# A change to a kernel

A Trainium2 kernel in raw Bass. Each change is traced through the code before it is run; then its result is given, and at the end why.

## The inputs

From the reference program:

~~~python
D_MODEL = 1024
BATCH = 1
SEQ = 1024
DEPTH = 1
CHUNK = 64
LEFT_CHUNKS = 8
BAND = LEFT_CHUNKS + 1
CONV_WIDTH = D_MODEL // 2
CONV_GROUP = 64
CONV_GROUPS = CONV_WIDTH // CONV_GROUP
CONV_K = 3
HEAD_DIM = 64
N_HEADS = (D_MODEL - CONV_WIDTH) // HEAD_DIM
ATTN_WIDTH = N_HEADS * HEAD_DIM
MIX_WIDTH = CONV_WIDTH + ATTN_WIDTH
IN_COLS = 3 * CONV_WIDTH + 3 * ATTN_WIDTH
REL_CLIP = 128
REL_TABLE = (CHUNK - 1) + REL_CLIP + 1
D_FF = 4 * D_MODEL
EPS = 1e-6
NEG_INF = -1e30
kernel_name = "hybrid_conv_chunkattn_block"
_drawn_inputs = setup_inputs
def setup_inputs(seed: int = 0) -> dict:
    key = jax.random.key(seed)
    ks = jax.random.split(key, 16)
    f32 = jnp.float32
    nrm = lambda k, shp, sc: jax.random.normal(k, shp, f32) * sc
    gain = lambda k, shp: 1.0 + 0.01 * jax.random.normal(k, shp, f32)
    return {
        "x": jax.random.normal(ks[0], (BATCH, SEQ, D_MODEL), f32),
        "norm_mix_g": gain(ks[1], (DEPTH, D_MODEL)),
        "w_in": nrm(ks[2], (DEPTH, D_MODEL, IN_COLS), D_MODEL ** -0.5),
        "conv_w": nrm(ks[3], (DEPTH, CONV_K, CONV_WIDTH), CONV_K ** -0.5),
        "conv_b": nrm(ks[4], (DEPTH, CONV_WIDTH), 0.01),
        "q_norm_g": gain(ks[5], (DEPTH, HEAD_DIM)),
        "k_norm_g": gain(ks[6], (DEPTH, HEAD_DIM)),
        "rel_bias": nrm(ks[7], (DEPTH, N_HEADS, REL_TABLE), 0.1),
        "conv_out_g": gain(ks[8], (DEPTH, CONV_WIDTH)),
        "attn_out_g": gain(ks[9], (DEPTH, ATTN_WIDTH)),
        "w_out": nrm(ks[10], (DEPTH, MIX_WIDTH, D_MODEL), MIX_WIDTH ** -0.5),
        "norm_mlp_g": gain(ks[11], (DEPTH, D_MODEL)),
        "w_mlp_in": nrm(ks[12], (DEPTH, D_MODEL, D_FF), D_MODEL ** -0.5),
        "w_mlp_out": nrm(ks[13], (DEPTH, D_FF, D_MODEL), D_FF ** -0.5),
    }
def setup_inputs(seed=0):
    import zlib
    import numpy as np
    out = dict(_drawn_inputs(seed))
    spreads = {}
    factors = {'norm_mix_g': 3.826,
     'conv_b': 64.0,
     'q_norm_g': 8.0,
     'k_norm_g': 8.0,
     'conv_out_g': 58.037,
     'attn_out_g': 56.689,
     'norm_mlp_g': 36.648,
     'rel_bias': 5.814}
    for name, (base, spread) in spreads.items():
        noise = np.random.default_rng([zlib.crc32(name.encode()), seed]).standard_normal(out[name].shape)
        drawn = base * np.exp(spread * noise) if base else spread * noise
        out[name] = __import__('jax').numpy.asarray(drawn.astype(out[name].dtype))
    for name, factor in factors.items():
        out[name] = (out[name] * factor).astype(out[name].dtype)
    return out
~~~

## The kernel

This version passes the check below. Parts that the changes do not touch are left out, as marked.

~~~python
import concourse.bass as bass
from concourse import mybir
from contextlib import ExitStack
F32 = mybir.dt.float32
F32R = mybir.dt.float32r
ALU = mybir.AluOpType
ACT = mybir.ActivationFunctionType
AX = mybir.AxisListType
P = 128
SEQ = 1024
DM = 1024
FF = 4 * DM
CHUNK = 64
LEFT = 8
CW = DM // 2
HD = 64
NHEAD = CW // HD
NTAB = 192
CLIP = 128
EPS = 1e-6
NEG = -1e30
NT = SEQ // P
KD = DM // P
HALF = 512
NH2 = SEQ // HALF
NPAIR = CW // P
PAIR = P // HD
MAXB = LEFT * CHUNK // P + 1
BANDW = MAXB * P
UNITS = NT * PAIR
FT = 4
NFB = FF // (FT * P)
REVW = BANDW + P - 1
VARY = BANDW - 2 * P
SKEW = REVW - VARY
PASSES = ((0, 0), (0, 1), (1, 0))
HI, LO = 0, 1
CBASE = {"q": 3 * CW, "k": 4 * CW, "v": 5 * CW, "C": CW, "H": 2 * CW, "B": 0}
ORDER = ("q", "k", "v", "C", "H", "B")
NW = len(ORDER)
NSLOT = 3
def build(nc, x, norm_mix_g, w_in, conv_w, conv_b, q_norm_g, k_norm_g, rel_bias,
          conv_out_g, attn_out_g, w_out, norm_mlp_g, w_mlp_in, w_mlp_out, out):
    ctx = ExitStack()
    with ctx:
        BASE = 16512
        KB = 1024
        RA, RB, RC, RD, RE = (BASE + KB * o for o in (0, 64, 96, 128, 192))
        def plan(at):
            cur = [at]
            def put(name, shape, dt):
                size = 4
                for n in shape[1:]:
                    size *= n
                t = nc.alloc_sbuf_tensor_at(name, list(shape), dt, offset=cur[0])
                cur[0] += (size + 31) // 32 * 32
                return t
            return put, cur
        actT = nc.alloc_sbuf_tensor_at("actT", [P, 2, KD, SEQ], F32R, offset=RA)
        xin = nc.alloc_sbuf_tensor_at("xin", [P, NT, DM], F32, offset=RB)
        ymix = nc.alloc_sbuf_tensor_at("ymix", [P, NT, KD, P], F32, offset=RB)
        put, top = plan(RB)
        w1 = put("w1", [P, 2, 2, KD, P], F32R)
        relu = put("relu", [P, 2, HALF], F32)
        hsq = put("hsq", [P, 2, HALF], F32)
        assert top[0] <= RC
        h = nc.alloc_sbuf_tensor_at("h", [P, NT, DM], F32, offset=RC)
        put, top = plan(RC)
        qT = put("qT", [P, 2, SEQ], F32R)
        zs = put("zs", [P, 3, HALF], F32)
        sq = put("sq", [P, 3, HALF], F32)
        cs = put("cs", [P, HALF], F32)
        ub = put("ub", [P, HALF + 2], F32)
        on = put("on", [P, 2, HALF], F32)
        osq_at = top[0]
        osq = put("osq", [P, HALF], F32)
        assert top[0] <= RD
        vT = nc.alloc_sbuf_tensor_at("vT", [P, HALF], F32, offset=osq_at)
        wo = nc.alloc_sbuf_tensor_at("wo", [P, KD, 2, DM], F32R, offset=RD)
        hid = nc.alloc_sbuf_tensor_at("hid", [P, 2, FT, SEQ], F32R, offset=RD)
        w2 = nc.alloc_sbuf_tensor_at("w2", [P, 2, FT, DM], F32R, offset=RD + 32 * KB)
        put, top = plan(RD)
        wsl = put("wsl", [P, NSLOT, 2, KD, P], F32R)
        WO_EARLY = NSLOT
        kT = put("kT", [P, 2, SEQ], F32R)
        V = put("V", [P, NT, PAIR, 2, HD], F32R)
        bias = put("bias", [P, PAIR, BANDW], F32)
        prob = put("prob", [P, 2, BANDW], F32)
        pT = put("pT", [P, 2, BANDW], F32R)
        sqh = put("sqh", [P, 2, HALF], F32R)
        sql = put("sql", [P, 2, HALF], F32R)
        uT = put("uT", [P, 2, P], F32)
        assert top[0] <= RE
        woraw = nc.alloc_sbuf_tensor_at("woraw", [P, 2 * KD, SEQ], F32, offset=RA)
        junk = nc.alloc_sbuf_tensor_at("junk", [P, DM], F32, offset=RD + 52 * KB)
        rb = nc.alloc_sbuf_tensor_at("rb", [NHEAD, NTAB], F32, offset=RD + 57 * KB)
        rev = nc.alloc_sbuf_tensor_at("rev", [NHEAD, REVW], F32, offset=RD + 58 * KB)
        put, top = plan(RE)
        raw = put("raw", [P, 2, KD * P], F32)
        gB = put("gB", [P, DM], F32)
        ident = put("ident", [P, P], F32)
        ones = put("ones", [P, P], F32R)
        prm_all = put("prm_all", [P, 6, NPAIR], F32)
        prm = put("prm", [P, 6], F32)
        gqk = put("gqk", [P, 2], F32)
        eps = put("eps", [P, 1], F32)
        ssx = put("ssx", [P, NT], F32)
        sdx = put("sdx", [P, NT], F32)
        rsx = put("rsx", [P, NT], F32)
        negm = put("negm", [P, UNITS], F32)
        esum = put("esum", [P, UNITS], F32)
        orl = put("orl", [P, 8], F32)
        oss = put("oss", [P, 8], F32)
        osd = put("osd", [P, 8], F32)
        ors = put("ors", [P, 8], F32)
        assert top[0] <= nc.sbuf_usable_end
        def col(t):
            c = (t + NT // 2) % NT * P
            return slice(c, c + P)
        W0, W1_, W2_, CB, CG, AG = range(6)
        PJ = ctx.enter_context(nc.psum_tensor("PJ", [P, 2, HALF], F32))
        SC = ctx.enter_context(nc.psum_tensor("SC", [P, 2 * HALF], F32))
        PT = ctx.enter_context(nc.psum_tensor("PT", [P, 2 * HALF], F32))
        OB = ctx.enter_context(nc.psum_tensor("OB", [P, HALF], F32))
        SS = ctx.enter_context(nc.psum_tensor("SS", [P, HALF], F32))
        UP, UQ = OB[:, 0:2 * P].rearrange("p (b c) -> p b c", b=2), OB[:, 2 * P:4 * P]
        MM2BANK = [SC[:, 0:HALF], SC[:, HALF:2 * HALF], PT[:, 0:HALF], PT[:, HALF:2 * HALF], OB[:, :], SS[:, :]]
        revd = nc.dram_tensor("revd", [NHEAD, REVW], F32, kind="Internal").ap()
        skewd = nc.dram_tensor("skewd", [NHEAD, P, SKEW], F32, kind="Internal").ap()
        names = """
        x_in g_in prm_in rel_in rev_out skew_out bias_in x_again g_again out_written
        consts act_warm passed mask_set masks_ok prm_g rev_built
        ssx_done sdx_done rsx_done xs_done tr_done xhi_done xlo_done junk_done
        whi_done w_ready proj_done ones_done vt_done sc_done pt_done pv_done us_done uq_done oq_done ot_done
        prm_ready halo_done sql_done rs_done zn_done rsc_done znc_done qklo_done vlo_done u_done t1_done t2_done t3_done y_done
        sm_done ptlo_done rl_done osc_done osq_done oss_done ors_done on_done
        zs_done sq_done sqh_done hi_done vcopy_done cs_done vhi_done exp_done pthi_done ss_read osd_done
        wohi_done wo_ready woq_ready ymhi_done ym_ready mix_done hadd_done
        mm1_done mm2_done relu_done hsq_done hhi_done hlo_done acc_done
        """.split()
        s = {n: ctx.enter_context(nc.semaphore(n)) for n in names}
        PRIMED = 3
        def wait_alone(eng, sem, value):
            eng.wait_ge(sem, value)
            eng.sem_inc(s["passed"], 1)
        x_in = [ctx.enter_context(nc.semaphore(f"x_in{i}")) for i in range(NT)]
        raw_in = [ctx.enter_context(nc.semaphore(f"raw_in{i}")) for i in range(2)]
        wor_in = [ctx.enter_context(nc.semaphore(f"wor_in{i}")) for i in range(KD)]
        xr_in = [ctx.enter_context(nc.semaphore(f"xr_in{i}")) for i in range(NT)]
        x_t = x[0].rearrange("(t p) d -> p t d", p=P)
        out_t = out[0].rearrange("(t p) d -> p t d", p=P)
        w_in_t = w_in[0].rearrange("(k p) c -> p k c", p=P)
        w1_t = w_mlp_in[0].rearrange("(k p) f -> p k f", p=P)
        raw_k = raw[:, :, :].rearrange("p r (k c) -> p r k c", c=P)
        N_B = NPAIR * NW
        POOL_WO = (0, 1, 2, 4, 6)
        VEC_WO = (3, 5, 7)
        RAW_B = N_B // 2
        G = 2 * NW
        D_ORDER = (("w1", 0), ("w1", 1), ("w2", 0), ("w2", 1), ("w1", 2), ("w2", 2), ("w1", 3), ("w2", 3))
        ND = len(D_ORDER)
        block = ctx.enter_context(nc.Block())
        @block.sync
        def _(sp):
            def load_in(it, w, more=0):
                cols = bass.ds(it * P + (CBASE[ORDER[w]] + more * P), P)
                sp.dma_start(raw_k[:, w % 2], w_in_t[:, :, cols]).then_inc(raw_in[w % 2], 16)
            for t in range(NT):
                sp.dma_start(xin[:, t, :], x_t[:, t, :]).then_inc(x_in[t], 16)
                if t == 0:
                    sp.dma_start(gB[:, :], bass.AP(norm_mix_g.tensor, 0, [[0, P], [1, DM]])).then_inc(s["g_in"], 16)
                if t in (1, 3):
                    load_in(0, t // 2)
            for i, g in enumerate((q_norm_g, k_norm_g)):
                for r in range(PAIR):
                    sp.dma_start(gqk[r * HD:(r + 1) * HD, i:i + 1], g.rearrange("o d -> d o"),
                                 allow_slow_non_contiguous=True).then_inc(s["prm_in"], 16)
            for j, g in ((W0, conv_w[0, 0]), (W1_, conv_w[0, 1]), (W2_, conv_w[0, 2]), (CB, conv_b[0]),
                         (CG, conv_out_g[0]), (AG, attn_out_g[0])):
                sp.dma_start(prm_all[:, j, :], g.rearrange("(i p) -> p i", p=P),
                             allow_slow_non_contiguous=True).then_inc(s["prm_in"], 16)
            sp.wait_ge(s["rev_built"], 3)
            sp.dma_start(revd, rev[:, :]).then_inc(s["rev_out"], 16)
            with sp.Fori(1, NPAIR) as nxt:
                for w in range(2, NW + 2):
                    sp.wait_ge(s["w_ready"], nxt * NW + (w - 1 - NW))
# ... lines 187 to 194 left out
            def load_mlp(b, j, more=0):
                kind, f = D_ORDER[j]
                f += more * FT
                if kind == "w1":
                    sp.dma_start(raw_k[:, j % 2], w1_t[:, :, bass.ds(b * (FT * P) + f * P, P)]).then_inc(raw_in[j % 2], 16)
                else:
                    sp.dma_start(raw[:, j % 2, :], w_mlp_out[0, bass.ds(b * (FT * P) + f * P, P), :]).then_inc(raw_in[j % 2], 16)
            for j in range(2):
                sp.wait_ge(s["w_ready"], N_B - 1 + j)
                load_mlp(0, j)
            for t in range(NT):
                if t == 0:
                    sp.wait_ge(s["sc_done"], NPAIR * UNITS)
                if t == 2:
                    sp.wait_ge(s["qklo_done"], NPAIR * 4)
                if t == 3:
                    sp.wait_ge(s["mix_done"], 1)
                sp.dma_start(h[:, t, :], x_t[:, t, :]).then_inc(xr_in[t], 16)
            sp.dma_start(gB[:, :], bass.AP(norm_mlp_g.tensor, 0, [[0, P], [1, DM]])).then_inc(s["g_again"], 16)
            with sp.Fori(2, NFB + 1) as nxt:
                for j in range(2, ND + 2):
                    sp.wait_ge(s["w_ready"], nxt * ND + (N_B + j - 1 - 2 * ND))
                    load_mlp(nxt, j % ND, -2 if j < ND else -1)
            for j in range(2, ND):
                sp.wait_ge(s["w_ready"], N_B + (NFB - 1) * ND + j - 1)
                load_mlp(NFB - 1, j)
            for t in range(NT):
                sp.wait_ge(s["acc_done"], (NFB - 1) * 2 * NT + 2 * (t + 1))
                sp.dma_start(out_t[:, t, :], h[:, t, :]).then_inc(s["out_written"], 16)
            sp.wait_ge(s["out_written"], 16 * NT)
        @block.gpsimd
        def _(pool):
            nc.gpsimd.memset(ident[:, :], 0.0).then_inc(s["consts"], 1)
            pool.wait_ge(s["consts"], 1)
            nc.gpsimd.affine_select(out=ident[:, :], in_=ident[:, :], compare_op=ALU.not_equal, fill=1.0, base=0,
                                    pattern=[[-1, P]], channel_multiplier=1).then_inc(s["consts"], 1)
            with pool.Fori(0, NPAIR) as it:
                for w in range(NW):
                    sl = w % NSLOT
                    pool.wait_ge(raw_in[w % 2], it * (NW // 2 * 16) + 16 * (w // 2 + 1))
                    wait_alone(pool, s["proj_done"], it * G + (PRIMED + (w + 1 if w >= NSLOT else w - 2)))
                    nc.gpsimd.tensor_copy(wsl[:, sl, HI], raw_k[:, w % 2]).then_inc(s["whi_done"], 1)
                    pool.wait_ge(s["whi_done"], it * NW + (w + 1))
                    nc.gpsimd.tensor_tensor(wsl[:, sl, LO], raw_k[:, w % 2], wsl[:, sl, HI].bitcast(F32),
                                            ALU.subtract).then_inc(s["w_ready"], 1)
            for k in POOL_WO:
                pool.wait_ge(s["wohi_done"], k + 1)
                nc.gpsimd.tensor_tensor(wo[:, k, LO, :].rearrange("p (a c) -> p a c", a=2), woraw[:, 2 * k:2 * k + 2, 0:HALF],
                                        wo[:, k, HI, :].rearrange("p (a c) -> p a c", a=2).bitcast(F32), ALU.subtract
                                        ).then_inc(s["woq_ready"], 1)
            pool.wait_ge(s["tr_done"], NT + NT // 2)
            with pool.Fori(0, NFB) as b:
                for j, (kind, f) in enumerate(D_ORDER):
                    pool.wait_ge(raw_in[j % 2], b * (ND // 2 * 16) + 16 * (RAW_B + j // 2 + 1))
                    if kind == "w1":
                        wait_alone(pool, s["mm1_done"], b * (2 * FT) + (PRIMED + 2 * f - 2))
                        hi, lo, src = w1[:, f % 2, HI], w1[:, f % 2, LO], raw_k[:, j % 2]
                    else:
                        wait_alone(pool, s["mm2_done"], b * (2 * NT) + 1)
                        hi, lo, src = w2[:, HI, f], w2[:, LO, f], raw[:, j % 2, :]
                    nc.gpsimd.tensor_copy(hi, src).then_inc(s["whi_done"], 1)
                    pool.wait_ge(s["whi_done"], b * ND + (N_B + j + 1))
                    nc.gpsimd.tensor_tensor(lo, src, hi.bitcast(F32), ALU.subtract).then_inc(s["w_ready"], 1)
        GROUPS = (("q", 0), ("k", 0), ("v", 0), ("q", 1), ("k", 1), ("v", 1),
                  ("C", 0), ("H", 0), ("B", 0), ("C", 1), ("H", 1), ("B", 1))
        QKGROUP = (0, 1, 3, 4)
        TURN = (-1, 0, 2, 3, 4, 6)
        OTURN = (5, 9)
        LAST_OTURN = 7
        NLEAD = 4
        REST = (G - NLEAD) * 3 * KD
        FILL = (15,) * 12 + (12,) * 4
        FILL_LAST = (14,) * 12 + (12, 12, 0, 0)
        def half(n):
            return slice(n * HALF, (n + 1) * HALF)
        def zbuf(n):
            return n % 2 if n < 4 else 2
        def keys(u):
            return min(u // 2 + 1, MAXB)
        def score_at(u):
            return P if keys(u) == MAXB else 0
        @block.scalar
        def _(act):
            act.sem_inc(s["ss_read"], 2)
            act.dma_start(rb[:, :], rel_bias[0]).then_inc(s["rel_in"], 16)
            act.wait_ge(s["masks_ok"], 3)
            act.activation(osd[:, 0:1], eps[:, 0:1], ACT.Sqrt).then_inc(s["act_warm"], 1)
            def x_stats(t):
                act.wait_ge(x_in[t], 16)
                if t:
                    act.wait_ge(s["ssx_done"], t)
                act.activation(junk[:, :], xin[:, t, :], ACT.Square, accum_out=ssx[:, t:t + 1]).then_inc(s["ssx_done"], 1)
                act.wait_ge(s["ssx_done"], t + 1)
                act.activation(sdx[:, t:t + 1], ssx[:, t:t + 1], ACT.Sqrt, bias=eps[:, 0:1],
                               scale=1.0 / DM).then_inc(s["sdx_done"], 1)
            def x_hi(t):
                act.wait_ge(s["tr_done"], t + 1)
                act.activation(actT[:, HI, :, t * P:(t + 1) * P],
                               (SC, PT)[t % 2][:, :].rearrange("p (k c) -> p k c", c=P), ACT.Copy).then_inc(s["xhi_done"], 1)
            for t in range(NT):
                x_stats(t)
                if t >= 2:
                    x_hi(t - 2)
            def squares(it, n, src):
                act.activation(sq[:, zbuf(n)], src, ACT.Square).then_inc(s["sq_done"], 1)
                act.activation(sqh[:, n % 2], src, ACT.Square).then_inc(s["sqh_done"], 1)
            def take(it, n):
                if n >= 2:
                    act.wait_ge(s["qklo_done"], it * 4 + (n - 1))
                g = QKGROUP[n]
                act.wait_ge(s["proj_done"], it * G + (PRIMED + g + 1))
                act.activation(zs[:, n % 2], PJ[:, g % 2], ACT.Copy).then_inc(s["zs_done"], 1)
                squares(it, n, PJ[:, g % 2])
            def deviation(it, n):
                act.wait_ge(s["ones_done"], it * 6 + (n + 1))
                act.activation(sq[:, zbuf(n)], SS[:, :], ACT.Sqrt, bias=eps[:, 0:1], scale=1.0 / HD).then_inc(s["ss_read"], 1)
            def qk_hi(it, n):
                act.wait_ge(s["zn_done"], it * 4 + (n + 1))
                act.activation((qT, kT)[n % 2][:, HI, half(n // 2)], zs[:, n % 2], ACT.Copy).then_inc(s["hi_done"], 1)
            def v_copy(it, n):
                g = 2 + 3 * n
                act.wait_ge(s["proj_done"], it * G + (PRIMED + g + 1))
                act.activation(vT[:, :], PJ[:, g % 2], ACT.Copy).then_inc(s["vcopy_done"], 1)
            def v_hi(it, n):
                act.wait_ge(s["vt_done"], it * 2 + (n + 1))
                act.activation(V[:, 4 * n:4 * n + 4, :, HI],
                               PT[:, HALF:SEQ].rearrange("p (t a d) -> p t a d", t=4, a=PAIR), ACT.Copy
                               ).then_inc(s["vhi_done"], 1)
            def c_copy(it, n):
                g = 6 + 3 * n
                act.wait_ge(s["proj_done"], it * G + (PRIMED + g + 1))
                if n:
                    act.wait_ge(s["u_done"], it * 2 + 1)
                act.activation(cs[:, :], PJ[:, g % 2], ACT.Copy).then_inc(s["cs_done"], 1)
            def exps(it, u):
                L = P * keys(u)
                act.wait_ge(s["sm_done"], it * UNITS + (u + 1))
                act.activation(prob[:, u % 2, 0:L], prob[:, u % 2, 0:L], ACT.Exp, bias=negm[:, u:u + 1], scale=-1.0,
                               accum_out=esum[:, u:u + 1]).then_inc(s["exp_done"], 1)
            def pt_hi(it, u):
                L = P * keys(u)
                act.wait_ge(s["pt_done"], it * UNITS + (u + 1))
                act.activation(pT[:, HI, 0:L], PT[:, 0:L], ACT.Copy).then_inc(s["pthi_done"], 1)
            def o_dev(it, g):
                act.wait_ge(s["oss_done"], it * 2 + (g + 1))
                act.activation(osd[:, :], oss[:, :], ACT.Sqrt, bias=eps[:, 0:1], scale=1.0 / HD).then_inc(s["osd_done"], 1)
            def o_store(it, g):
                act.wait_ge(s["ot_done"], it * 2 + (g + 1))
                act.activation(ymix[:, 4 * g:4 * g + 4, bass.ds(it + NPAIR, 1), :].rearrange("p t o c -> p t (o c)"),
                               SS[:, :].rearrange("p (t c) -> p t c", c=P), ACT.Copy,
                               scale=prm[:, AG:AG + 1]).then_inc(s["ss_read"], 1)
            def bias_load(it):
                for lo, hi, c0 in ((0, HD, 0), (HD, P, CHUNK)):
                    c1 = BANDW - CHUNK if lo == 0 else BANDW
                    act.dma_start(bias[lo:hi, :, c0:VARY],
                                  bass.AP(revd.tensor, it * (PAIR * REVW), [[0, hi - lo], [REVW, PAIR], [1, VARY - c0]])
                                  ).then_inc(s["bias_in"], 16)
                    act.dma_start(bias[lo:hi, :, VARY:c1],
                                  bass.AP(skewd.tensor, it * (PAIR * P * SKEW) + (lo * (SKEW - 1) + P - 1),
                                          [[SKEW - 1, hi - lo], [P * SKEW, PAIR], [1, c1 - VARY]])
                                  ).then_inc(s["bias_in"], 16)
            def ym_hi(t):
                act.activation(actT[:, HI, :, col(t)], ymix[:, t], ACT.Copy).then_inc(s["ymhi_done"], 1)
            def wo_hi(k):
                act.wait_ge(wor_in[k], 16)
                act.activation(wo[:, k, HI, :].rearrange("p (a c) -> p a c", a=2), woraw[:, 2 * k:2 * k + 2, 0:HALF], ACT.Copy
                               ).then_inc(s["wohi_done"], 1)
            def iteration(it, last):
                exps(it, 0)
                for u in range(UNITS):
                    if u + 1 < UNITS:
                        exps(it, u + 1)
                    pt_hi(it, u)
                    if u == 0:
                        take(it, 2)
                    if u == 1:
                        deviation(it, 2)
                    if u == 2:
                        take(it, 3)
                    if u == 3:
                        qk_hi(it, 2)
                        v_copy(it, 1)
                    if u == 4:
                        deviation(it, 3)
                        v_hi(it, 1)
                    if u == 5:
                        c_copy(it, 0)
                    if u == 6:
                        qk_hi(it, 3)
                    if u == 9:
                        act.wait_ge(s["y_done"], it * 2 + 1)
                        squares(it, 4, zs[:, 2])
                    if u == 10:
                        o_dev(it, 0)
                        c_copy(it, 1)
                    if u == 11:
                        deviation(it, 4)
                    if u == 12:
                        o_store(it, 0)
                    if u == 13 and last:
                        act.wait_ge(s["proj_done"], PRIMED + NPAIR * G)
                        act.wait_ge(s["ss_read"], it * 8 + (OTURN[0] + 3))
                        act.wait_ge(s["znc_done"], it * 2 + 1)
                        ym_hi(0)
                        wo_hi(0)
                    if u == 13:
                        act.wait_ge(s["y_done"], it * 2 + 2)
                        squares(it, 5, zs[:, 2])
                    if u == 14 and not last:
                        take(it + 1, 0)
                        deviation(it, 5)
                    if u == 14 and last:
                        ym_hi(1)
                        wo_hi(1)
                if not last:
                    deviation(it + 1, 0)
                    take(it + 1, 1)
                    bias_load(it + 1)
                    qk_hi(it + 1, 0)
                    deviation(it + 1, 1)
                    o_dev(it, 1)
                    v_copy(it + 1, 0)
                    qk_hi(it + 1, 1)
                    v_hi(it + 1, 0)
                    o_store(it, 1)
                else:
                    wo_hi(2)
                    deviation(it, 5)
                    act.wait_ge(s["pv_done"], NPAIR * UNITS)
                    wo_hi(3)
                    wo_hi(4)
                    o_dev(it, 1)
                    for k in range(5, KD):
                        wo_hi(k)
                    o_store(it, 1)
                    act.wait_ge(s["znc_done"], 2 * NPAIR)
                    act.activation(osd[:, 0:1], eps[:, 0:1], ACT.Copy).then_inc(s["mix_done"], 1)
                    ym_hi(2)
                    ym_hi(3)
            act.wait_ge(s["rev_out"], 16)
            act.dma_start(skewd, bass.AP(revd.tensor, VARY, [[REVW, NHEAD], [0, P], [1, SKEW]])).then_inc(s["skew_out"], 16)
            take(0, 0)
            x_hi(NT - 2)
            x_hi(NT - 1)
            take(0, 1)
            deviation(0, 0)
            qk_hi(0, 0)
            deviation(0, 1)
            v_copy(0, 0)
            act.wait_ge(s["skew_out"], 16)
            bias_load(0)
            v_hi(0, 0)
            qk_hi(0, 1)
            with act.Fori(0, NPAIR - 1) as it:
                iteration(it, False)
            iteration(NPAIR - 1, True)
            def hn_hi(t):
                act.wait_ge(s["tr_done"], NT + t + 1)
                act.activation(actT[:, HI, :, col(t)],
                               (PT, SC)[t % 2][:, :].rearrange("p (k c) -> p k c", c=P), ACT.Copy).then_inc(s["xhi_done"], 1)
            for t in range(NT):
                act.wait_ge(s["hadd_done"], 2 * t + 2)
                act.wait_ge(s["ym_ready"], t + 1)
                act.activation(ymix[:, t].rearrange("p k c -> p (k c)"), h[:, t, :], ACT.Square,
                               accum_out=ssx[:, t:t + 1]).then_inc(s["ssx_done"], 1)
                act.wait_ge(s["ssx_done"], NT + t + 1)
                act.activation(sdx[:, t:t + 1], ssx[:, t:t + 1], ACT.Sqrt, bias=eps[:, 0:1],
                               scale=1.0 / DM).then_inc(s["sdx_done"], 1)
                if t + 4 < NT:
                    ym_hi(t + 4)
                if t >= 1:
                    hn_hi(t - 1)
            hn_hi(NT - 1)
            with act.Fori(0, NFB) as b:
                def h_relu(g):
                    act.wait_ge(s["mm1_done"], b * (2 * FT) + (PRIMED + g + 1))
                    act.activation(relu[:, g % 2], PJ[:, g % 2], ACT.Relu).then_inc(s["relu_done"], 1)
                def h_hi(g):
                    act.wait_ge(s["hsq_done"], b * (2 * FT) + (g + 1))
                    act.activation(hid[:, HI, g // 2, half(1 - g % 2)], hsq[:, g % 2], ACT.Copy
                                   ).then_inc(s["hhi_done"], 1)
                for g in range(2 * FT):
                    h_relu(g)
                    h_hi(g)
        @block.vector
        def _(dve):
            vec = nc.vector
            vec.memset(eps[:, :], EPS).then_inc(s["masks_ok"], 1)
            vec.memset(bias[0:HD, :, BANDW - CHUNK:BANDW], NEG).then_inc(s["masks_ok"], 1)
            vec.memset(bias[HD:P, :, 0:CHUNK], NEG).then_inc(s["masks_ok"], 1)
            vec.memset(ones[:, :].bitcast(F32), 0.0).then_inc(s["mask_set"], 1)
            dve.wait_ge(s["mask_set"], 1)
# ... lines 487 to 494 left out
            def x_scale(t):
                dve.wait_ge(s["sdx_done"], t + 1)
                vec.reciprocal(rsx[:, t:t + 1], sdx[:, t:t + 1]).then_inc(s["rsx_done"], 1)
                dve.wait_ge(s["rsx_done"], t + 1)
                vec.scalar_tensor_tensor(xin[:, t, :], xin[:, t, :], rsx[:, t:t + 1], gB[:, :],
                                         ALU.mult, ALU.mult).then_inc(s["xs_done"], 1)
            def lo_part(t, cols, banks=(SC, PT)):
                vec.tensor_tensor(actT[:, LO, :, cols], banks[t % 2][:, :].rearrange("p (k c) -> p k c", c=P),
                                  actT[:, HI, :, cols].bitcast(F32), ALU.subtract).then_inc(s["xlo_done"], 1)
# ... lines 504 to 509 left out
            def squares_lo(it, n):
                dve.wait_ge(s["sqh_done"], it * 6 + (n + 1))
                vec.tensor_tensor(sql[:, n % 2], sq[:, zbuf(n)], sqh[:, n % 2].bitcast(F32), ALU.subtract
                                  ).then_inc(s["sql_done"], 1)
            def inverse(it, n, part=None, extra=0):
                b = zbuf(n)
                c = slice(0, HALF) if part is None else slice(part * (HALF // 2), (part + 1) * (HALF // 2))
                if part != 1:
                    dve.wait_ge(s["ss_read"], it * 8 + (TURN[n] + 3 + extra))
                op = vec.reciprocal(sq[:, b, c], sq[:, b, c])
                if part != 0:
                    op.then_inc(s["rs_done" if n < 4 else "rsc_done"], 1)
            def qk_scale(it, n):
                dve.wait_ge(s["rs_done"], it * 4 + (n + 1))
                vec.scalar_tensor_tensor(zs[:, n % 2], zs[:, n % 2], gqk[:, n % 2:n % 2 + 1], sq[:, n % 2],
                                         ALU.mult, ALU.mult).then_inc(s["zn_done"], 1)
            def qk_lo(it, n):
                dst = (qT, kT)[n % 2]
                dve.wait_ge(s["hi_done"], it * 4 + (n + 1))
                vec.tensor_tensor(dst[:, LO, half(n // 2)], zs[:, n % 2], dst[:, HI, half(n // 2)].bitcast(F32),
                                  ALU.subtract).then_inc(s["qklo_done"], 1)
            def conv_gate(it, n):
                g = 7 + 3 * n
                dve.wait_ge(s["proj_done"], it * G + (PRIMED + g + 1))
                dve.wait_ge(s["cs_done"], it * 2 + (n + 1))
                dve.wait_ge(s["halo_done"], it * 2 + (n + 1))
                vec.tensor_tensor(ub[:, 2:HALF + 2], PJ[:, g % 2], cs[:, :], ALU.mult).then_inc(s["u_done"], 1)
# ... lines 537 to 556 left out
            def conv_out(it, n):
                g = 8 + 3 * n
                dve.wait_ge(s["proj_done"], it * G + (PRIMED + g + 1))
                vec.tensor_tensor(zs[:, 2], PJ[:, g % 2], zs[:, 2], ALU.mult).then_inc(s["y_done"], 1)
            def conv_scale(it, n):
                dve.wait_ge(s["rsc_done"], it * 2 + (n + 1))
                vec.scalar_tensor_tensor(ymix[:, 4 * n:4 * n + 4, bass.ds(it, 1), :].rearrange("p t o c -> p t (o c)"),
                                         zs[:, 2].rearrange("p (t c) -> p t c", c=P), prm[:, CG:CG + 1],
                                         sq[:, 2].rearrange("p (t c) -> p t c", c=P), ALU.mult, ALU.mult
                                         ).then_inc(s["znc_done"], 1)
            def v_lo(it, n):
                dve.wait_ge(s["vhi_done"], it * 2 + (n + 1))
                t = slice(4 * n, 4 * n + 4)
                vec.tensor_tensor(V[:, t, :, LO], PT[:, HALF:SEQ].rearrange("p (t a d) -> p t a d", t=4, a=PAIR),
                                  V[:, t, :, HI].bitcast(F32), ALU.subtract).then_inc(s["vlo_done"], 1)
            def scores(it, u):
                L = P * keys(u)
                wait_alone(dve, s["sc_done"], it * UNITS + (u + 1))
                c0 = score_at(u)
                vec.tensor_tensor_reduce(out=prob[:, u % 2, 0:L], in0=SC[:, c0:c0 + L], in1=bias[:, u % 2, BANDW - L:BANDW],
                                         scale=-1.0, scalar=3.0e38, op0=ALU.add, op1=ALU.min,
                                         accum_out=negm[:, u:u + 1]).then_inc(s["sm_done"], 1)
            def pt_lo(it, u):
                L = P * keys(u)
                dve.wait_ge(s["pthi_done"], it * UNITS + (u + 1))
                vec.tensor_tensor(pT[:, LO, 0:L], PT[:, 0:L], pT[:, HI, 0:L].bitcast(F32), ALU.subtract
                                  ).then_inc(s["ptlo_done"], 1)
            def u_sum(it, u):
                dve.wait_ge(s["pv_done"], it * UNITS + (u + 1))
                if u >= 2:
                    dve.wait_ge(s["uq_done"], it * UNITS + (u - 1))
                vec.tensor_reduce(uT[:, u % 2], UP.rearrange("p b c -> p c b"), AX.X, ALU.add
                                  ).then_inc(s["us_done"], 1)
            og = on[:, :, :].rearrange("p g (u d) -> p g u d", d=HD)
            def o_sum(it, j):
                dve.wait_ge(s["uq_done"], it * UNITS + 2 * (j + 1))
                vec.tensor_reduce(og[:, j // 4, 2 * (j % 4):2 * (j % 4) + 2], UQ.rearrange("p (u a d) -> p u d a", u=2, a=2),
                                  AX.X, ALU.add).then_inc(s["oq_done"], 1)
            def per_unit(a):
                return a[:, :].rearrange("p (u o) -> p u o", o=1).broadcast_to([P, 8, HD])
            def o_scale(it, g):
                dve.wait_ge(s["exp_done"], it * UNITS + 8 * (g + 1))
                vec.reciprocal(orl[:, :], esum[:, 8 * g:8 * g + 8]).then_inc(s["rl_done"], 1)
                dve.wait_ge(s["rl_done"], it * 2 + (g + 1))
                dve.wait_ge(s["oq_done"], it * (UNITS // 2) + 4 * (g + 1))
                vec.tensor_tensor(og[:, g], og[:, g], per_unit(orl), ALU.mult).then_inc(s["osc_done"], 1)
                dve.wait_ge(s["osc_done"], it * 2 + (g + 1))
                vec.tensor_tensor(osq[:, :], on[:, g], on[:, g], ALU.mult).then_inc(s["osq_done"], 1)
                dve.wait_ge(s["osq_done"], it * 2 + (g + 1))
                vec.tensor_reduce(oss[:, :], osq[:, :].rearrange("p (u d) -> p u d", d=HD), AX.X, ALU.add
                                  ).then_inc(s["oss_done"], 1)
            def o_norm(it, g):
                dve.wait_ge(s["osd_done"], it * 2 + (g + 1))
                vec.reciprocal(ors[:, :], osd[:, :]).then_inc(s["ors_done"], 1)
                dve.wait_ge(s["ors_done"], it * 2 + (g + 1))
                vec.tensor_tensor(og[:, g], og[:, g], per_unit(ors), ALU.mult).then_inc(s["on_done"], 1)
            def ym_lo(t):
                dve.wait_ge(s["ymhi_done"], t + 1)
                vec.tensor_tensor(actT[:, LO, :, col(t)], ymix[:, t], actT[:, HI, :, col(t)].bitcast(F32), ALU.subtract
                                  ).then_inc(s["ym_ready"], 1)
            def wo_lo(k):
                dve.wait_ge(s["wohi_done"], k + 1)
                vec.tensor_tensor(wo[:, k, LO, :].rearrange("p (a c) -> p a c", a=2), woraw[:, 2 * k:2 * k + 2, 0:HALF],
                                  wo[:, k, HI, :].rearrange("p (a c) -> p a c", a=2).bitcast(F32), ALU.subtract
                                  ).then_inc(s["wo_ready"], 1)
            def extras(it, at, last):
# ... lines 623 to 672 left out
                if at == "13b":
                    conv_out(it, 1)
                if at == "14a" and not last:
                    squares_lo(it, 5)
                if at == "14a" and last:
                    ym_lo(0)
                if at == "15a" and last:
                    ym_lo(1)
                    squares_lo(it, 5)
                if at == "15a" and not last:
                    squares_lo(it + 1, 0)
                    inverse(it, 5, 0)
                if at == "15b" and not last:
                    inverse(it, 5, 1)
            def iteration(it, last):
# ... lines 688 to 692 left out
                for u in range(UNITS):
                    if u % 2 and u >= 3:
                        o_sum(it, (u - 3) // 2)
                    if u + 1 < UNITS:
# ... lines 697 to 748 left out
            for t in range(NT):
                dve.wait_ge(xr_in[t], 16)
                for a in range(2):
                    if t == NT - 1 and a == 1:
                        dve.wait_ge(s["mm2_done"], 1)
                    else:
# ... lines 755 to 771 left out
                def h_square(g):
                    dve.wait_ge(s["relu_done"], b * (2 * FT) + (g + 1))
                    vec.scalar_tensor_tensor(hsq[:, g % 2], PJ[:, g % 2], 0.0, relu[:, g % 2], ALU.max, ALU.mult
                                             ).then_inc(s["hsq_done"], 1)
                def h_lo(g):
                    dve.wait_ge(s["hhi_done"], b * (2 * FT) + (g + 1))
                    c = half(1 - g % 2)
                    vec.tensor_tensor(hid[:, LO, g // 2, c], hsq[:, g % 2], hid[:, HI, g // 2, c].bitcast(F32),
                                      ALU.subtract).then_inc(s["hlo_done"], 1)
# ... lines 781 to 789 left out
        def _(pe):
            mm = nc.tensor.matmul
            pe.sem_inc(s["proj_done"], PRIMED)
            pe.sem_inc(s["mm1_done"], PRIMED)
            pe.wait_ge(s["consts"], 2)
            def x_transpose(t):
                pe.wait_ge(s["xs_done"], t + 1)
                if t >= 2:
                    pe.wait_ge(s["xlo_done"], t - 1)
                bank = (SC, PT)[t % 2]
                for k in range(KD):
                    last = nc.tensor.transpose(bank[:, k * P:(k + 1) * P], xin[:, t, k * P:(k + 1) * P], ident[:, :])
                last.then_inc(s["tr_done"], 1)
            def group_product(it, g, r, first=False, cols=slice(0, HALF)):
                kind, hf = GROUPS[g]
                w, k, (a, b) = ORDER.index(kind), r // 3, PASSES[r % 3]
                if r == 0:
                    if hf == 0:
                        pe.wait_ge(s["w_ready"], it * NW + (w + 1))
                    if g in (0, 1):
                        if not first:
                            pe.wait_ge(s[("u_done", "y_done")[g]], it * 2)
                    else:
# ... lines 813 to 816 left out
                        pe.wait_ge(s[sem], it * per + count)
                c = slice(hf * HALF + cols.start, hf * HALF + cols.stop)
                last = mm(PJ[:, g % 2, cols], wsl[:, w % NSLOT, a, k], actT[:, b, k, c],
                          start=(r == 0), stop=(r == 3 * KD - 1))
                if r == 3 * KD - 1 and cols.stop == HALF:
                    last.then_inc(s["proj_done"], 1)
            def sum_squares(it, n, extra=0):
                pe.wait_ge(s["sql_done"], it * 6 + (n + 1))
                pe.wait_ge(s["ss_read"], it * 8 + (TURN[n] + 2 + extra))
                mm(SS[:, :], ones[:, :], sqh[:, n % 2], start=True, stop=False)
                mm(SS[:, :], ones[:, :], sql[:, n % 2], start=False, stop=True).then_inc(s["ones_done"], 1)
# ... lines 828 to 843 left out
            def prob_transpose(it, u):
                pe.wait_ge(s["exp_done"], it * UNITS + (u + 1))
                if u == 8:
                    pe.wait_ge(s["vlo_done"], it * 2 + 2)
                if u:
                    pe.wait_ge(s["ptlo_done"], it * UNITS + u)
                for j in range(keys(u)):
                    last = nc.tensor.transpose(PT[:, j * P:(j + 1) * P], prob[:, u % 2, j * P:(j + 1) * P], ident[:, :])
                last.then_inc(s["pt_done"], 1)
            def prob_v(it, u):
# ... lines 854 to 856 left out
                if u == 0:
                    pe.wait_ge(s["vlo_done"], it * 2 + 1)
                if u % 2 == 0 and u:
                    pe.wait_ge(s["oq_done"], it * (UNITS // 2) + u // 2)
                for j in range(nb):
# ... lines 862 to 865 left out
            def u_transpose(it, u):
                pe.wait_ge(s["us_done"], it * UNITS + (u + 1))
                nc.tensor.transpose(UQ[:, u % 2 * P:(u % 2 + 1) * P], uT[:, u % 2], ident[:, :]).then_inc(s["uq_done"], 1)
            def o_transpose(it, g, turn):
                pe.wait_ge(s["on_done"], it * 2 + (g + 1))
                pe.wait_ge(s["ss_read"], it * 8 + (turn + 2))
                for t in range(4):
                    last = nc.tensor.transpose(SS[:, t * P:(t + 1) * P], on[:, g, t * P:(t + 1) * P], ident[:, :])
                last.then_inc(s["ot_done"], 1)
            def w_out_products(t, hf, k):
                for n, (a, b) in enumerate(PASSES):
                    last = mm(SC[:, half(hf)] if t == 1 else PJ[:, hf], actT[:, a, k, col(t)], wo[:, k, b, half(hf)],
                              start=(k == 0 and n == 0), stop=(k == KD - 1 and n == 2))
                if k == KD - 1:
                    last.then_inc(s["mm2_done" if t == NT - 1 and hf else "proj_done"], 1)
            def w_out_both(k, tiles=(0, 1)):
                for t in tiles:
                    if k == 0:
                        pe.wait_ge(s["ym_ready"], t + 1)
                    if t == 0:
                        mine, sem = (POOL_WO, "woq_ready") if k in POOL_WO else (VEC_WO, "wo_ready")
                        pe.wait_ge(s[sem], mine.index(k) + 1)
                    for hf in range(2):
                        w_out_products(t, hf, k)
            def v_transpose(it, n):
                pe.wait_ge(s["vcopy_done"], it * 2 + (n + 1))
                for t in range(4):
                    last = nc.tensor.transpose(PT[:, HALF + t * P:HALF + (t + 1) * P], vT[:, t * P:(t + 1) * P], ident[:, :])
                last.then_inc(s["vt_done"], 1)
            def iteration(it, last):
                n = 0
                def fill(count):
                    nonlocal n
                    for m in range(n, n + count):
                        g = NLEAD + m // (3 * KD)
                        group_product(it + g // G, g % G, m % (3 * KD))
                    n += count
                def extras(at):
                    if at == "1a":
                        sum_squares(it, 2)
                    if at == "4a":
                        sum_squares(it, 3)
                    if at == "4b":
                        v_transpose(it, 1)
                    if at == "10b":
                        sum_squares(it, 4)
                    if at == "12a":
                        o_transpose(it, 0, OTURN[0])
                    if at == "14b" and not last:
                        sum_squares(it, 5)
                    if at == "15b" and not last:
                        sum_squares(it + 1, 0)
                    if last:
                        if at == "15a":
                            w_out_both(0, (0,))
                        if at == "15b":
                            w_out_both(0, (1,))
                            w_out_both(1, (0,))
                score(it, 0)
                fill(4)
                for u in range(UNITS):
                    count = (FILL_LAST if last else FILL)[u] - (4 if u == 0 else 0)
                    if u >= 2:
                        u_transpose(it, u - 2)
                    if u + 1 < UNITS:
                        score(it, u + 1)
                    fill(count // 2)
                    extras(f"{u}a")
                    if u >= 1:
                        prob_v(it, u - 1)
                    prob_transpose(it, u)
                    fill(count - count // 2)
                    extras(f"{u}b")
                if not last:
                    rest = REST + 4 * 3 * KD - n
                    fill(rest - 54)
                    u_transpose(it, UNITS - 2)
                    prob_v(it, UNITS - 1)
                    fill(8)
                    u_transpose(it, UNITS - 1)
                    fill(10)
                    sum_squares(it + 1, 1)
                    fill(18)
                    v_transpose(it + 1, 0)
                    fill(12)
                    o_transpose(it, 1, OTURN[1])
                    fill(6)
                else:
                    assert n == REST
                    u_transpose(it, UNITS - 2)
                    prob_v(it, UNITS - 1)
                    sum_squares(it, 5)
                    w_out_both(1, (1,))
                    u_transpose(it, UNITS - 1)
                    for k in range(2, KD):
                        w_out_both(k)
                        if k == 4:
                            o_transpose(it, 1, LAST_OTURN)
            for t in range(3):
                x_transpose(t)
            pe.wait_ge(s["xlo_done"], 2)
            for r in range(3 * KD):
                if r == 18:
                    x_transpose(3)
                group_product(0, 0, r, first=True, cols=slice(0, HALF // 2))
            pe.wait_ge(s["xlo_done"], 4)
            for r in range(3 * KD):
                if r == 12:
                    x_transpose(4)
                group_product(0, 0, r, first=True, cols=slice(HALF // 2, HALF))
            pe.wait_ge(s["mask_set"], 3)
            for g in (1,):
                for r in range(3 * KD):
                    if r in (4, 12, 20):
                        x_transpose(5 + r // 8)
                    group_product(0, g, r, first=True)
                if g:
                    sum_squares(0, 0, 1)
            for r in range(3 * KD):
                group_product(0, 2, r)
            sum_squares(0, 1, 1)
            pe.wait_ge(s["xlo_done"], NT)
            for r in range(3 * KD):
                group_product(0, 3, r)
                if r == 10:
                    v_transpose(0, 0)
            with pe.Fori(0, NPAIR - 1) as it:
                iteration(it, False)
            iteration(NPAIR - 1, True)
            def h_transpose(t):
                pe.wait_ge(s["xs_done"], NT + t + 1)
                if t >= 2:
                    pe.wait_ge(s["xlo_done"], NT + t - 1)
                bank = (PT, SC)[t % 2]
                for k in range(KD):
                    last = nc.tensor.transpose(bank[:, k * P:(k + 1) * P], ymix[:, t, k, :], ident[:, :])
                last.then_inc(s["tr_done"], 1)
            for t in range(2, NT):
                pe.wait_ge(s["ym_ready"], t + 1)
                for hf in range(2):
                    pe.wait_ge(s["hadd_done"], 2 * t - 1 + hf if t > 2 else 1 + hf)
                    for k in range(KD):
                        w_out_products(t, hf, k)
                if t == 2:
                    h_transpose(0)
                h_transpose(t - 1)
            def mm1(b, g, r0=0, r1=3 * KD):
                f = g // 2
                if r0 == 0:
                    if g % 2 == 0:
                        pe.wait_ge(s["w_ready"], b * ND + (N_B + D_ORDER.index(("w1", f)) + 1))
                    if g >= 2:
                        pe.wait_ge(s["hsq_done"], b * (2 * FT) + (g - 1))
                for r in range(r0, r1):
                    k, (x0, x1) = r // 3, PASSES[r % 3]
                    last = mm(PJ[:, g % 2], w1[:, f % 2, x0, k], actT[:, x1, k, half(1 - g % 2)],
                              start=(r == 0), stop=(r == 3 * KD - 1))
                if r1 == 3 * KD:
                    last.then_inc(s["mm1_done"], 1)
            def mm2(t, a, f):
                for n, (x0, x1) in enumerate(PASSES):
                    last = mm(MM2BANK[2 * (t % 3) + a], hid[:, x0, f, col(t)], w2[:, x1, f, half(a)],
                              start=(f == 0 and n == 0), stop=(f == FT - 1 and n == 2))
                if f == FT - 1:
                    last.then_inc(s["mm2_done"], 1)
            def mlp_block(b):
                for g in range(1, 2 * FT):
                    mm1(b, g)
                pe.wait_ge(s["w_ready"], b * ND + (N_B + ND))
                for fs in (range(FT - 1), range(FT - 1, FT)):
                    pe.wait_ge(s["hlo_done"], b * (2 * FT) + (2 * fs[-1] + 1))
                    for t in range(2):
                        for a in range(2):
                            for f in fs:
                                mm2(t, a, f)
                pe.wait_ge(s["hlo_done"], b * (2 * FT) + 2 * FT)
                for t in range(2, NT):
                    for a in range(2):
                        if t >= 3:
                            pe.wait_ge(s["acc_done"], b * (2 * NT) + (2 * (t - 3) + a + 1))
                        for f in range(FT):
                            mm2(t, a, f)
            pe.wait_ge(s["xlo_done"], NT + NT // 2)
            pe.wait_ge(s["hadd_done"], 2 * NT - 1)
            mm1(0, 0, 0, 15)
            h_transpose(NT - 1)
            mm1(0, 0, 15, 3 * KD)
            pe.wait_ge(s["hadd_done"], 2 * NT)
            pe.wait_ge(s["xlo_done"], 2 * NT)
            with pe.Fori(0, NFB - 1) as b:
                mlp_block(b)
                mm1(b + 1, 0)
            mlp_block(NFB - 1)
_INS = ["x", "norm_mix_g", "w_in", "conv_w", "conv_b", "q_norm_g", "k_norm_g", "rel_bias",
        "conv_out_g", "attn_out_g", "w_out", "norm_mlp_g", "w_mlp_in", "w_mlp_out"]
def kernel(**inputs):
    import numpy as np
    import concourse.bacc as bacc
    from concourse.bass_utils import run_bass_kernel_spmd
    nc = bacc.Bacc("TRN2", target_bir_lowering=False, num_devices=1)
    arrays, args = {}, []
    for name in _INS:
        a = np.ascontiguousarray(inputs[name])
        arrays[f"in_{name}"] = a
        args.append(nc.dram_tensor(f"in_{name}", a.shape, mybir.dt.from_np(a.dtype), kind="ExternalInput").ap())
    args.append(nc.dram_tensor("out_0", (1, SEQ, DM), F32, kind="ExternalOutput").ap())
    build(nc, *args)
    r = run_bass_kernel_spmd(nc, [arrays], core_ids=[0])
    return r.results[0]["out_0"]
~~~

## The check

Each version is built for the chip and then run in the instruction-level simulator with its race detector on. The run must end, and the outputs must be finite and agree with the reference within bounds. A version can fail by a data race, a semaphore race, a deadlock, NaN or inf, wrong values, a read of memory that it has not written, or a refusal by the build. The simulator fills memory that was never written with NaN and refuses most reads of bytes that still belong to an earlier tile.

## Change 1, to the kernel above

~~~diff
--- before.py
+++ after.py
@@ -263,7 +263,7 @@
         LAST_OTURN = 7
         NLEAD = 4
         REST = (G - NLEAD) * 3 * KD
-        FILL = (15,) * 12 + (12,) * 4
+        FILL = (14,) * 8 + (15,) * 8
         FILL_LAST = (14,) * 12 + (12, 12, 0, 0)
         def half(n):
             return slice(n * HALF, (n + 1) * HALF)
@@ -412,8 +412,8 @@
                     bias_load(it + 1)
                     qk_hi(it + 1, 0)
                     deviation(it + 1, 1)
+                    v_copy(it + 1, 0)
                     o_dev(it, 1)
-                    v_copy(it + 1, 0)
                     qk_hi(it + 1, 1)
                     v_hi(it + 1, 0)
                     o_store(it, 1)
@@ -947,9 +947,8 @@
                     sum_squares(it + 1, 1)
                     fill(18)
                     v_transpose(it + 1, 0)
-                    fill(12)
+                    fill(18)
                     o_transpose(it, 1, OTURN[1])
-                    fill(6)
                 else:
                     assert n == REST
                     u_transpose(it, UNITS - 2)
~~~

### Trace

1. The hunks, in order.
- `FILL` becomes `(14,)*8 + (15,)*8`. It moves the `group_product` matmuls (PJ banks, `proj_done`, `w_ready`) relative to the unit work in non-last iterations.
- ScalarE tail: `v_copy(it + 1, 0)` moves ahead of `o_dev(it, 1)`. This touches `vT`, `PJ[:, 0]`, `vcopy_done`, `oss_done`, `osd_done` and `proj_done`.
- TensorE tail: `fill(12); o_transpose; fill(6)` becomes `fill(18); o_transpose`. This touches SS, `on_done`, `ss_read` and `ot_done`.

2. Fill counts. The old sum is 180 + 48 = 228 and the new sum is 112 + 120 = 232. `REST` = 8 × 24 = 192, so `rest` = 288 − n.
- Old: 60, so `fill(6)`. New: 56, so `fill(rest - 54)` = `fill(2)`.
- The new tail adds 8 + 10 + 18 + 18 = 54, ending at 234 + 54 = 288. All twelve groups are still issued.
- `sum_squares(it + 1, 1)` stays at m = 252 and `v_transpose(it + 1, 0)` stays at m = 270, as before.

3. Where `vT` lives. `osq_at = top[0]` is followed by `osq = put("osq", [P, HALF], F32)`, and `vT = nc.alloc_sbuf_tensor_at("vT", [P, HALF], F32, offset=osq_at)`. The two names cover the same 2048 bytes per partition.

4. Who touches those bytes near the tail of iteration `it`:
- VectorE in `o_scale(it, 1)` writes them: `vec.tensor_tensor(osq[:, :], on[:, g], on[:, g], ALU.mult).then_inc(s["osq_done"], 1)`.
- VectorE then reads them: `vec.tensor_reduce(oss[:, :], osq[:, :]...).then_inc(s["oss_done"], 1)`.
- ScalarE in `v_copy` writes them: `act.activation(vT[:, :], PJ[:, g % 2], ACT.Copy)`.
- TensorE in `v_transpose` reads `vT` after `vcopy_done`.

5. The old order. `o_dev(it, 1)` opens with `act.wait_ge(s["oss_done"], it * 2 + (g + 1))`, which is 2 for it = 0, 4 for it = 1 and 6 for it = 2. That value arrives only when the reduce over `osq` completes. `v_copy(it + 1, 0)` came after it on ScalarE, so this wait kept the `vT` write behind both `osq` accesses.

6. The new order. Does anything else hold `v_copy` back?
- Its own wait is `proj_done >= (it+1)*12 + 3 + 2 + 1`, which is 18, 30 and 42 for it = 0, 1, 2. That is group 2 of the next iteration: m = 240..263, finished inside the first `fill(18)`.
- Earlier ScalarE waits in the tail are `ones_done`, `proj_done` and `zn_done`. For `deviation(it + 1, 1)`, `ones_done >= (it+1)*6 + 2` comes from `sum_squares` at m = 252.

7. Do those TensorE points imply `oss_done`? Before m = 264 TensorE waits on, among others:
- `us_done` in `u_transpose` (value 16 for it = 0);
- `oq_done` up to 7 in `prob_v(it, 14)`;
- `sql_done` in `sum_squares(it + 1, 1)`, from `squares_lo(it + 1, 1)`;
- `ss_read >= (it+1)*8 + 2`, a ScalarE count.

`o_scale(it, 1)` needs `oq_done >= it*8 + 8`, which needs `uq_done` 16 from `u_transpose(it, 15)` at m = 242. The only printed TensorE wait that follows `o_scale(it, 1)` is `on_done` in `o_transpose`, now at m = 288, after group 2. The printed lines therefore give no chain from `oss_done` to the moved write.

The order of VectorE's tail and the waits of `group_product` for g = 2 are left out. In the printed code, `o_dev` is the only waiter on `oss_done`. A ScalarE write to `vT` thus stands unordered against VectorE's write and read of `osq`, first at it = 0.

8. Deadlock from the swap? `v_copy` now blocks `o_dev` until m = 263. `o_dev` feeds `osd_done`, then `o_norm`, then `on_done`, which TensorE needs only at m = 288. `v_transpose` at m = 270 needs `vcopy_done`, which now comes earlier. The printed waits form no cycle.

9. The later `o_transpose`. Its waits are unchanged: `on_done >= it*2 + 2` and `ss_read >= it*8 + 11`. `o_store(it, 1)` stays last on ScalarE. Group 3 of the next iteration (m = 264..287) writes `PJ[:, 1]`, last read by `take(it + 1, 1)`, which precedes `o_store`. Nothing it needs sits behind the transposes.

10. The new `FILL` inside the unit loop.
- Cumulative counts are 14(u+1) through u = 7 (112), then 127, 142, …, 202 at u = 13, 217 and 232.
- The first twelve units are within 4 of `FILL_LAST` (14 each), whose consumers are placed identically.
- `take(it + 1, 0)` at u = 14 needs m = 215. It follows `pt_hi(14)` and `exps(15)`; the count reaches 217 at the end of u = 14, before "15b" needs `squares_lo(it + 1, 0)`. No hang arises here.
- `conv_out(it, 1)` at "13b" needs m = 191. u = 13 starts at 187 and its first half reaches 194 before `prob_transpose(13)`, so this is met.

11. Weighing. The counts close and no printed wait forms a cycle. The one lost guard is `act.wait_ge(s["oss_done"], ...)` ahead of the `vT` write onto `osq`'s bytes. An unseen VectorE ordering could cover it. On the printed lines, the forecast is a data race between `v_copy(1, 0)` and `o_scale(0, 1)` in the first tail.

Verdict before the run: it fails with a data race (chance of passing: 17 in 100).

### Result

The version failed with a data race.

~~~text
RaceCondition: Single-core race (core 0)
WRITE(osq_62) without proper synchronization with prior op WRITE(vT_63) which is Activation instruction #111, but this WRITE is only synchronized with Activation instructions through #104.
Prior Instruction I-844 : ACT Activation wait:S[proj_done]>=R[Activation_tmp_841] out=[dt.float32@vT_63_set:[[512, 128], [1, 512]]] in=[dt.float32@PJ_set:[[1024, 128], [1, 512]], 0, 1, 0] func=ActivationFunctionType.Copy  update:S[vcopy_done]++1
Current Instruction I-1566 : DVE TensorTensor wait:S[osc_done]>=R[DVE_tmp_1336] out=[dt.float32@osq_62_set:[[512, 128], [1, 512]]] in=[dt.float32@on_61_set+512:[[1024, 128], [1, 512]], dt.float32@on_61_set+512:[[1024, 128], [1, 512]]] op=AluOpType.mult  update:S[osq_done]++1
~~~

## Trying a fix

Step 7 already found this fault. Activation #111 is the moved `v_copy` writing `vT`; the current write is `o_scale(it, 1)` on `osq`, whose engine knows Activation only through #104. Restoring `o_dev` first puts its `oss_done` wait ahead of that copy, ordering both `osq` accesses.

~~~diff
--- before.py
+++ after.py
@@ -413,6 +413,6 @@
                     qk_hi(it + 1, 0)
                     deviation(it + 1, 1)
+                    o_dev(it, 1)
                     v_copy(it + 1, 0)
-                    o_dev(it, 1)
                     qk_hi(it + 1, 1)
                     v_hi(it + 1, 0)
~~~

The `vT` write again follows the reduce over `osq`, as in the passing kernel. `FILL` and the later `o_transpose` stay, and the tail still ends at 288. Group 1 of the next iteration now starts at m = 216, inside u = 14, and needs `y_done` from `conv_out(it, 1)` at "13b", which needs nothing later. The main risk is a hidden consumer in the left-out VectorE order that fits the old counts only; a pass is likely. Chance of passing: 88 in 100.

The patched version passed the check.

The pass confirms that the one swap was the fault; `FILL` and the later `o_transpose` pass together, neither tested alone. The patch cures the fault, though it was not run on a chip. It gives up the early `v_copy`. A separate buffer for `vT` could keep the swap, but after `osq` it would overrun `RD` by 32 bytes, so it would have to go elsewhere, as after `ors` if `nc.sbuf_usable_end` allows.

## Why change 1 failed

The rule comes from the Trainium skill page "Trainium Architecture — The Big Picture": engines run in parallel, and only semaphores order them. Before the change, the `oss_done` wait in `o_dev(it, 1)` held the next `vT` write behind both accesses to `osq`. A chip would be exposed too: squares can overwrite `vT` before `v_transpose` reads it, or V data can enter the `oss` reduce.

The trace in hindsight. The forecast was right. Steps 3 to 7 decided it, and they hold. Step 10's bound holds too: through u = 11 the counts are 172 against 168 for `FILL_LAST`. Step 9's last sentence rested on the left-out `group_product` waits for g = 3; the pass of the patched version, which keeps the later `o_transpose`, supports it. Step 7 rested on the left-out VectorE tail, and said so; the failed run settles that doubt. The message does not print the iteration; the first tail is likely.

To carry over. When an instruction is moved ahead of a neighbour on its engine, list the waits it no longer stands behind, and check them against every access by another engine to the bytes it reads or writes, including those of tensors with another name that overlap them.
